# A change to a kernel

A Trainium2 kernel in raw Bass. Each change is traced through the code before it is run; then its result is given, and at the end why.

## The inputs

From the reference program:

~~~python
D_MODEL = 1024
BATCH = 1
SEQ = 512
DEPTH = 2
MEM_LEN = 256
Q_BLOCK = 128
MAX_GROUPS = 8
N_BRANCHES = 4
BRANCH_WIDTH = 256
MLA_HEADS = 4
MLA_NOPE = 64
MLA_ROPE = 32
MLA_V = 64
MLA_Q_RANK = 384
MLA_KV_RANK = 256
ROPE_THETA = 10000.0
SB_HEADS = 4
SB_HEAD_DIM = 64
FOX_HEADS = 4
FOX_HEAD_DIM = 64
MEM_HEADS = 4
MEM_HEAD_DIM = 64
MERGE_RANK = 128
RMS_EPS = 1e-6
LN_EPS = 1e-5
DEEPNORM_ALPHA = (2 * DEPTH) ** 0.25
DEEPNORM_BETA = (8 * DEPTH) ** -0.25
IN_SPLITS = (
    MLA_Q_RANK,
    MLA_KV_RANK,
    MLA_ROPE,
    3 * SB_HEADS * SB_HEAD_DIM,
    3 * FOX_HEADS * FOX_HEAD_DIM,
    FOX_HEADS,
    MEM_HEADS * MEM_HEAD_DIM,
    N_BRANCHES * BRANCH_WIDTH,
    MERGE_RANK,
)
IN_WIDTH = sum(IN_SPLITS)
HEAD_DIM = 64
GRID_W = 64
NQ_A = 4
NKV_A = 2
NQ_B = 4
NKV_B = 2
NH_C = 4
NQ_D = 4
NKV_D = 2
DIFF_DIM = HEAD_DIM // 2
BRANCH_W = 4 * HEAD_DIM
D_MIX = 4 * BRANCH_W
WINDOW = 128
NA_KH = 8
NA_KW = 16
EPS = 1e-6
NEG_INF = -1e30
_drawn_inputs = setup_inputs
def setup_inputs(seed=0):
    out = dict(first_inputs(seed))
    for name, value in second_inputs(seed + 1).items():
        if name != "x":
            out[name + "_2"] = value
    return out
def setup_inputs(seed=0):
    import zlib
    import numpy as np
    out = dict(_drawn_inputs(seed))
    spreads = {}
    factors = {'mem': 5.462,
     'mla_q_norm': 8.0,
     'mla_w_qb': 4.766,
     'mla_kv_norm': 8.0,
     'mla_w_kvb': 3.329,
     'fox_forget_bias': 3.524,
     'w_mem_kv': 5.187,
     'norm_g_2': 4.154,
     'qn_a_2': 8.0,
     'kn_a_2': 8.0,
     'sink_b_2': 8.0,
     'rpb_c_2': 8.0,
     'lam_q2_2': 4.734,
     'lam_k2_2': 8.0,
     'subln_d_2': 8.0,
     'final_g_2': 2.779}
    for name, (base, spread) in spreads.items():
        noise = np.random.default_rng([zlib.crc32(name.encode()), seed]).standard_normal(out[name].shape)
        drawn = base * np.exp(spread * noise) if base else spread * noise
        out[name] = __import__('jax').numpy.asarray(drawn.astype(out[name].dtype))
    for name, factor in factors.items():
        out[name] = (out[name] * factor).astype(out[name].dtype)
    return out
~~~

## The kernel

This version passes the check below. Parts that the changes do not touch are left out, as marked.

~~~python
import itertools
from contextlib import ExitStack
import numpy as np
import concourse.bass as bass
import concourse.mybir as mybir
F32 = mybir.dt.float32
F32R = mybir.dt.float32r
I32 = mybir.dt.int32
ALU = mybir.AluOpType
ACT = mybir.ActivationFunctionType
AXX = mybir.AxisListType.X
P = 128
S = 512
D = 1024
# ... lines 15 to 25 left out
    at = 0
    def put(name, a):
        nonlocal at
        a = np.asarray(a, np.float32)
        if a.shape[0] < P:
            a = np.concatenate([a, np.zeros((P - a.shape[0], a.shape[1]), np.float32)])
        CONST_COLS[name] = (at, at + a.shape[1])
        at += a.shape[1]
        parts.append(a)
# ... lines 35 to 91 left out
    def __init__(self, sem, step=1):
        self.sem, self.step, self.n, self.values = sem, step, 0, {}
    def mark(self, *keys, ends=()):
        self.n += self.step
        for k in keys:
            self.values[k] = self.n
        for use in ends:
            use.ended[self] = self.n
        return self.step
    def at(self, key):
        return self.values.get(key, 0)
class Counted:
    def then_inc(self, sem, n):
        return self
    def wait_ge(self, sem, n):
        return self
# ... lines 108 to 113 left out
class Waits:
    def __init__(self, e):
        self.e, self.seen = e, {}
    def wait_ge(self, signal, value):
        if self.seen.get(signal, 0) < value:
            self.seen[signal] = value
            self.e.wait_ge(signal.sem, value)
class Use:
    def __init__(self, slot, before):
        self.slot, self.before, self.ended = slot, before, {}
# ... lines 124 to 138 left out
def give(*uses):
    for u in uses:
        u.slot.busy, u.slot.since = False, next(GIVEN)
class Step:
    def __init__(self, kind, **at):
# ... lines 144 to 150 stand in the diff
        return 0, 2
    if br in ("mla", "sb", "fox"):
        return 0, i + 1
    if br == "B":
# ... lines 155 to 183 left out
def weights_in_order():
    out = []
    for l in range(2):
        for name, c0, n in (("mq", 2212, 256), ("g3", 3236, 256)):
            out.append((name, 8, n, l, c0))
# ... lines 189 to 193 left out
                                               ("fq", 1440), ("fk", 1696), ("fv", 1952))]
        out.append(("mr", 8, 128, l, 3492))
        out += [("mga", 9, 128, l, 128 * m) for m in range(8)]
# ... lines 197 to 203 stand in the diff
        out += [("wo2a", 6, 256, l, 256 * m) for m in range(4)]
        out.append(("wo2b", 2, D, l, 0))
    return out
WEIGHTS = weights_in_order()
# ... lines 208 to 210 left out
def plan(known):
    steps, measured, table = [], {}, [None]
    def put(kind, **at):
        sets = FUNCTIONS.get(kind)
        if sets and table[0] not in sets:
            table[0] = sets[0]
            steps.append(Step("set", name=sets[0]))
        if kind == "table" and at["n"] == 12:
            table[0] = LOGS
        steps.append(Step(kind, **at))
        return steps[-1]
    banks = [Slot(i) for i in range(8)]
    ALL, G, OB = Ring(banks), Ring(banks[0:3]), Ring(banks[7:8])
    GR, AT = [ALL], Ring(banks[3:7])
# ... lines 225 to 257 left out
    def wdone(j):
        last = next(s for s in reversed(steps) if s.kind == "mm" and s["j"] == j)
# ... lines 260 to 267 left out
    def gemm(mode, j, c0, c1, act, ks, n=S, tile=0, b=None, off=0, start=True):
        if b is None:
            b = GR[0].take()
        yield from pieces(ks, start=start, mode=mode, j=j, c0=c0, c1=c1, act=act, n=n, tile=tile, b=b, off=off)
        return b
    def drain(g):
        while True:
            try:
                next(g)
            except StopIteration as e:
                return e.value
    def run(g):
        last = None
        for x in g:
            if x is not None:
                last = x
        return last
    def features(ep, i, src=()):
# ... lines 286 to 308 left out
    def attention(l, br, front, finish):
# ... lines 310 to 346 left out
        before, late = None, None
# ... lines 348 to 373 left out
    def softmax_front(l, br, c, i, sm, rt):
# ... lines 375 to 396 left out
    def out_gated(u, yc):
        def f(l, br, c, ob):
            ta = TA.take()
            put("out", l=l, br=br, c=c, b=ob, ta=ta, u=u, yc=yc)
            give(ta)
        return [u], f
# ... lines 403 to 405 left out
    def rest_of(g):
        while step(g) is not None:
            pass
    def alongside(tag, main, fill, tail=iter(())):
        GR[0], AT.slots = (Ring(banks[0:2]), banks[2:7]) if tag[0] == "D" else (G, banks[3:7])
# ... lines 411 to 442 left out
    def finish_main(tail):
        rest_of(tail)
        GR[0] = ALL
# ... lines 446 to 639 left out
    for l in range(2):
# ... lines 641 to 648 left out
        box = {}
        tail = alongside(f"mem{l}", attention(l, "mem", softmax_front, out_gated(u, 6)), mla_proj(l, box))
        u_before, u, box = u, box["u"], {}
        def then(tail, *uses, f=None):
            yield from tail
            give(*uses)
            if f:
                f()
# ... lines 657 to 662 left out
        tail = then(tail, u_before, f=(lambda: put("mkreload")) if l == 0 else None)
        tail = alongside(f"mla{l}", attention(l, "mla", softmax_front, out_gated(u, 0)), sb_proj(), tail)
        u_before, u, box = u, box["u"], {}
        tail = alongside(f"sb{l}", attention(l, "sb", stick_front, out_gated(u, 2)), fox_proj(l, box), then(tail, u_before))
        u_before, u = u, box["u"]
        tail = then(tail, u_before)
        tail = alongside(f"fox{l}", attention(l, "fox", softmax_front, out_gated(u, 4)), merge_most(l), tail)
# ... lines 670 to 673 left out
        for m in range(8):
            if m % 4 == 0:
                w = wnext("mgb")
            drain(merge_term(l, m, 2, w, 0, 128 * (m % 4), False))
# ... lines 678 to 700 left out
        for m in range(4):
            w = wnext("wo")
            for i in range(4):
                b = drain(gemm("tok", w, 0, 256, ("m", l), range(8), tile=i))
# ... lines 705 to 713 left out
    def project(l, br, box):
# ... lines 715 to 751 left out
        for n in range(3):
# ... lines 753 to 755 left out
            c0 = 128 * (n % 2)
# ... lines 757 to 775 left out
    def out_partial(l):
        for m in range(4):
            w = wnext("wo2a")
            for i in range(4):
                b = yield from gemm("tok", w, 0, 256, ("y2", l), range(6), tile=i)
                put("acc", l=l, m=m, i=i, b=b)
                give(b)
                yield
            wdone(w)
    for l in range(2):
        box, tail = {}, iter(())
        run(project(l, "A", box))
# ... lines 788 to 793 stand in the diff
            def scaled():
                held.append(GR[0].take())
                put("dsquares", l=l, c=c, b=held[0], ta=ta)
# ... lines 797 to 800 left out
            def gated():
                put("dsplit", l=l, c=c, ta=ta)
                give(ta)
# ... lines 804 to 841 stand in the diff
                put("xstore2", l=l, i=i, x=X[i])
            put("rms1", ep=3 + l, i=i, x0=X0)
            yield
            put("rms2", ep=3 + l, i=i)
            done.add(i)
            yield
            if l:
# ... lines 849 to 855 stand in the diff
            late.append(last_tile(i))
            advance_all(late)
        wdone(first["w"])
        if l == 0:
            def last_features(i):
                while i not in done:
# ... lines 862 to 872 left out
def bcast(src, l, n, p=P):
    row = src[l:l + 1, 0:n]
    return bass.AP(row.tensor, row.offset, [[0, p], [1, n]])
def rows(src):
    return src.rearrange("(k p) c -> p k c", p=P)
# ... lines 878 to 881 left out
def build(nc, ctx, a, out):
    def sb(name, shape, dt=F32):
        return ctx.enter_context(nc.sbuf_tensor(name, shape, dt))
    cst = sb("cst", [P, CONSTS.shape[1]])
    xh, xl = sb("xh", [P, 8, S], F32R), sb("xl", [P, 8, S], F32R)
    yh, yl = sb("yh", [P, 8, S], F32R), sb("yl", [P, 8, S], F32R)
    wr = sb("wr", [P, 2, 2048])
    wh, wl = sb("wh", [P, 2, 2048], F32R), sb("wl", [P, 2, 2048], F32R)
    setA = sb("setA", [P, 5120])
    setB = sb("setB", [P, 4096])
# ... lines 892 to 898 stand in the diff
    small = sb("small", [P, 3, 32])
    fwh, fwl = sb("fwh", [P, 8, 36], F32R), sb("fwl", [P, 8, 36], F32R)
    mrh, mrl = sb("mrh", [P, S], F32R), sb("mrl", [P, S], F32R)
    lam, sub, qna8, nsink = sb("lam", [P, 2]), sb("sub", [P, 2]), sb("qna8", [P, 2]), sb("nsink", [P, 2, 4])
    ls = sb("ls", [P, 4])
    stats = sb("stats", [P, 4, 36])
    banks = [ctx.enter_context(nc.psum_tensor(f"pb{i}", [P, S], F32)) for i in range(8)]
    def C(name, p0=0, p1=P):
# ... lines 907 to 926 left out
    zrow = setA[0:60, 2560:2816].rearrange("p (l c) -> p l c", l=2)
    lamt = setA[:, 2816:3072].rearrange("p (l f c) -> p l f c", l=2, f=4)
    pos_i = setA[0:96, 0:512].bitcast(I32)
    pos, ang, kk, red = (setA[0:96, 512 * i:512 * (i + 1)] for i in (1, 2, 3, 4))
    cos1, sin1 = tabs[0:96, 0, :], tabs[0:96, 1, :]
    tbf = tbias[:, :, :].rearrange("p a c -> p (a c)")
    mk = tbf[:, 0:512].rearrange("p (c s) -> p c s", c=2)
    mv = tbf[:, 512:1024].rearrange("p (c s) -> p c s", c=2)
    kp = setB[0:96, 3584:4096]
# ... lines 936 to 942 stand in the diff
              setA[:, 4096:5120].rearrange("p (t c) -> p t c", t=4))
    def narrow(reg, v0):
        return (reg[:, 0:1024].rearrange("p (c s) -> p c s", c=2), reg[:, 1024:2048].rearrange("p (c s) -> p c s", c=2),
                reg[:, v0:v0 + 1024].rearrange("p (t c) -> p t c", t=4))
    def paired(reg):
# ... lines 948 to 955 stand in the diff
    def pcol(name, k=0, p0=0, p1=P, n=1):
        c0 = names[name] + k
        return par[p0:p1, c0:c0 + n]
# ... lines 959 to 964 left out
        return nc.dram_tensor(name, (S, D), F32, kind="Internal").ap().rearrange("(t p) c -> p t c", p=P)
# ... lines 966 to 968 left out
    XS = [a["x"][0].rearrange("(t p) c -> p t c", p=P), scratch("x1"), scratch("x2"), scratch("x3"), outs]
    def signal(name, step=1):
        return Signal(ctx.enter_context(nc.semaphore(name)), step)
    feat, gemm, logit, turned, heado, aux = (signal(n) for n in ("feat", "gemm", "logit", "turned", "heado", "aux"))
    w_hi, a_hi, a_copy, a_att, a_turn, a_fn = (signal(n) for n in ("w_hi", "a_hi", "a_copy", "a_att", "a_turn", "a_fn"))
    w_lo, a_lo, v_copy, v_att, v_turn, v_fn = (signal(n) for n in ("w_lo", "a_lo", "v_copy", "v_att", "v_turn", "v_fn"))
    w_lo2, y_lo, p_fn = (signal(n) for n in ("w_lo2", "y_lo", "p_fn"))
    (d_cst, d_tail, d_mem, d_pos, d_par, d_lam, d_z, d_spread, d_mkvout, d_mkvin, d_fox, d_res, d_store, d_tab) = (
        signal(n, 16) for n in ("d_cst", "d_tail", "d_mem", "d_pos", "d_par", "d_lam", "d_z", "d_spread", "d_mkvout",
                                "d_mkvin", "d_fox", "d_res", "d_store", "d_tab"))
    d_x = [signal(f"d_x{i}", 16) for i in range(4)]
    d_w = [signal(f"d_w{i}", 16) for i in range(2)]
    d_bias = [signal(f"d_bias{i}", 16) for i in range(4)]
    SIGNALS = [feat, gemm, logit, turned, heado, aux, w_hi, a_hi, a_copy, a_att, a_turn, a_fn, w_lo, a_lo, v_copy, v_att,
               v_turn, v_fn, w_lo2, y_lo, p_fn, d_cst, d_tail, d_mem, d_pos, d_par, d_lam, d_z, d_spread, d_mkvout,
               d_mkvin, d_fox, d_res, d_store, d_tab, *d_x, *d_w, *d_bias]
    def weights(j, lo=False):
        _, kc, n = WEIGHTS[j][0:3]
        return (wl if lo else wh)[:, j % 2, 0:kc * n].rearrange("p (k c) -> p k c", k=kc)
    def n_chunks(j):
        return -(-WEIGHTS[j][1] * WEIGHTS[j][2] // 512)
    def pieces_of(j):
        name, kc, n, l, c0 = WEIGHTS[j]
        m = c0 // n
# ... lines 993 to 1009 stand in the diff
                return [((0, 8), (0, n), rows(src[:, c0:c0 + n]), (0, P))]
            return [((0, 8), (64 * k, 64 * k + 64), rows(src[:, c0 + 64 * h:c0 + 64 * h + 64]), (0, P))
                    for k, h in enumerate((0, 2, 1, 3))]
        if name in ("mga", "mgb"):
            up = a["w_merge_up"][l].rearrange("p (n c) -> p n c", n=4)
            c, ns = slice(c0, c0 + n), MERGE_FIRST if name == "mga" else (2,)
            return ([((3 * k, 3 * k + 2), (0, n), rows(a["w_branch"][l, b][:, c]), (0, P)) for k, b in enumerate(ns)] +
                    [((3 * k + 2, 3 * k + 3), (0, n), up[:, b:b + 1, c], (0, P)) for k, b in enumerate(ns)])
        src = (a["w_mem_kv"] if name.startswith("mkv") else a["mla_w_qb"] if name == "qb" else
               a["mla_w_kvb"] if name == "kvb" else a["w_out"] if name == "wo" else a["w_in"])[l]
        return [((0, kc), (0, n), rows(src[:, c0:c0 + n]), (0, P))]
    FIRST2 = next(j for j, x in enumerate(WEIGHTS) if x[0] == "Ag")
    LAST_READ = {}
    for s in STEPS:
        if s.kind == "mm":
            LAST_READ[s["act"][0:2]] = s["b"]
    def tensor_program(e):
        w = Waits(e)
        def weights_ready(j, upto):
            c = (upto - 1) // 512
# ... lines 1030 to 1036 stand in the diff
            elif what == "mem":
                w.wait_ge(a_lo, a_lo.at(("feat", "mem", 1, 1)))
            elif what == "nq":
                w.wait_ge(y_lo, y_lo.at(("normed", act[1], 2)))
            elif what == "nkv":
                w.wait_ge(y_lo, y_lo.at(("normed", act[1], 4)))
            elif what == "mr":
                w.wait_ge(a_lo, a_lo.at(("mergeup", act[1])))
            elif what == "y":
                w.wait_ge(y_lo, y_lo.at(("out", act[1], "fox" if act[2] == 2 else "sb", 1)))
# ... lines 1047 to 1055 stand in the diff
                if l == 0:
                    w.wait_ge(a_copy, a_copy.at(("mkv", 0, 0, 1)))
                    w.wait_ge(v_copy, v_copy.at(("mkv", 0, 1, 1)))
                else:
                    w.wait_ge(d_mkvin, d_mkvin.at("v"))
            elif br == "mla":
                w.wait_ge(v_fn, v_fn.at(("rope1", l, 4)))
                w.wait_ge(a_copy, a_copy.at(("mlav", l, 3)))
            elif br in PAIRED:
                w.wait_ge(v_fn, v_fn.at(("paired", l, br, 2)))
# ... lines 1066 to 1071 left out
        for s in STEPS:
# ... lines 1073 to 1075 left out
            elif k == "feat":
                ep, i, half, b = s["ep"], s["i"], s["half"], s["b"]
                if ep == 0:
                    w.wait_ge(d_x[i], d_x[i].at("x"))
                    src = xres[:, i, :]
                elif ep == "mem":
                    w.wait_ge(d_mem, d_mem.at("mem"))
# ... lines 1083 to 1092 left out
                for q in range(4):
                    c = 128 * (4 * half + q)
                    t = e.transpose(bank(b)[:, 128 * q:128 * q + 128], src[:, c:c + 128], C("ident"))
                t.then_inc(feat.sem, feat.mark(b, ("feat", ep, i, half), ends=s["src"]))
            elif k == "mm":
                j, b, mode, n, tile = s["j"], s["b"], s["mode"], s["n"], s["tile"]
                c0, c1, act = s["c0"], s["c1"], s["act"]
# ... lines 1100 to 1113 stand in the diff
                        r = q + (3 if act[0] == "nkv" else 0)
                        ps = bank(b)[0:c1 - c0, 0:n]
                        lh, ll, rh, rl = h_[:, q, c0:c1], l_[:, q, c0:c1], ah[:, r, 0:n], al[:, r, 0:n]
                    elif mode == "up":
                        ps = bank(b)
                        lh, ll, rh, rl = h_[:, q, c0:c1], l_[:, q, c0:c1], mrh[:, :], mrl[:, :]
# ... lines 1120 to 1197 left out
            elif k == "pv":
# ... lines 1199 to 1211 left out
                t.then_inc(heado.sem, heado.mark(b, *([("heado", l, br, c)] if ih else []), ends=s["t"]))
            elif k == "squares":
                b = s["b"]
                w.wait_ge(d_tail, d_tail.at("tail"))
# ... lines 1216 to 1221 left out
            elif k == "rope1":
                h, b = s["h"], s["b"]
                w.wait_ge(d_tail, d_tail.at("tail"))
# ... lines 1225 to 1258 left out
    def scalar_program(e):
# ... lines 1260 to 1262 left out
        for s in STEPS:
# ... lines 1264 to 1268 left out
            elif k == "cast":
                j, c = s["j"], s["c"]
                c0, c1 = 512 * c, min(512 * c + 512, WEIGHTS[j][1] * WEIGHTS[j][2])
                w.wait_ge(d_w[j % 2], d_w[j % 2].at(j))
# ... lines 1273 to 1341 left out
            elif k == "rroot":
# ... lines 1343 to 1345 left out
                act(tm(s["tm"]), bank(s["b"]), ACT.Ln, 1.0 / s["dim"], C("eps6")).then_inc(a_fn.sem, a_fn.mark())
                w.wait_ge(a_fn, a_fn.n)
                act(tm(s["tm"]), tm(s["tm"]), ACT.Exp, -0.5).then_inc(a_fn.sem, a_fn.mark(("root", s["tm"])))
            elif k == "normed":
                for n in s["grp"]:
                    w.wait_ge(v_fn, v_fn.at(("normed", s["l"], n)))
                    if s["l"]:
                        w.wait_ge(gemm, gemm.at(LAST_READ["y", 0]))
                    else:
                        w.wait_ge(gemm, gemm.at(LAST_READ["mem",]))
                    e.copy(yh[:, n, :], raw(n)).then_inc(a_hi.sem, a_hi.mark(("normed", s["l"], n)))
# ... lines 1357 to 1369 left out
            elif k == "foxsplit":
                w.wait_ge(d_fox, d_fox.at(s["l"]))
                if s["l"]:
                    w.wait_ge(gemm, gemm.at(("fox", 0)))
                src = tm(s["tm"])[:, 0:288].rearrange("p (k c) -> p k c", k=8)
                e.copy(fwh[:, :, :], src).then_inc(a_hi.sem, a_hi.mark(("foxsplit", s["l"])))
            elif k == "foxgate":
# ... lines 1377 to 1384 left out
                act(e_, e_, ACT.Ln, bias=C("one", 0, 36)).then_inc(a_fn.sem, a_fn.mark(("foxgate", s["l"])))
            elif k == "mergeup":
                w.wait_ge(gemm, gemm.at(s["b"]))
                if s["l"]:
                    w.wait_ge(gemm, gemm.at(LAST_READ["y", 0]))
                e.copy(mrh[:, :], bank(s["b"])).then_inc(a_hi.sem, a_hi.mark(("mergeup", s["l"])))
# ... lines 1391 to 1396 left out
            elif k == "xload":
# ... lines 1398 to 1401 left out
                w.wait_ge(heado, heado.at(("heado", l, "fox", 1)))
                w.wait_ge(d_store, d_store.at(("x", l)))
                e.dma_start(xres, XS[l]).then_inc(d_res.sem, d_res.mark())
                if l:
                    e.dma_start(grow, bcast(a["norm_g_2"], 0, D)).then_inc(d_res.sem, d_res.mark())
                e.dma_start(lnp[:, 0, :], bcast(a["ln_gain"], l, D)).then_inc(d_res.sem, d_res.mark())
                e.dma_start(lnp[:, 1, :], bcast(a["ln_bias"], l, D)).then_inc(d_res.sem, d_res.mark(("ln", l)))
            elif k == "merged":
                l, m = s["l"], s["m"]
                w.wait_ge(gemm, gemm.at(LAST_READ["x", l]))
                w.wait_ge(v_fn, v_fn.at(("macc", l, m)))
                w.wait_ge(p_fn, p_fn.at(("macc", l, m)))
                e.mul(xh[:, m, :], macc[:, m, :], 0.5).then_inc(a_hi.sem, a_hi.mark(("merged", l, m)))
            elif k == "norm_x":
                l, i, st = s["l"], s["i"], stats[:, s["i"], :]
                if s["n"] == 0:
                    w.wait_ge(v_fn, v_fn.at(("aggr", l, i)))
                    act(st[:, 26:27], st[:, 25:26], ACT.Ln, 1.0, C("eps5")).then_inc(a_fn.sem, a_fn.mark())
# ... lines 1420 to 1425 left out
            elif k == "rms1":
# ... lines 1427 to 1439 left out
                act(st[:, 32:33], st[:, 30:31], ACT.Ln, 1.0 / D, C("eps6")).then_inc(a_fn.sem, a_fn.mark())
# ... lines 1441 to 1486 left out
            elif k == "turn" and s["half"]:
# ... lines 1488 to 1492 left out
                t = e.copy(turns(t_)[:, lo:hi, 128 * i:128 * i + 128],
                           bank(b)[:, 0:128 * (hi - lo)].rearrange("p (j c) -> p j c", c=128))
                t.then_inc(a_turn.sem, a_turn.mark((t_, i), ends=(b,)))
            elif k == "out":
                l, br, c = s["l"], s["br"], s["c"]
                w.wait_ge(v_fn, v_fn.at(("gated", s["ta"])))
                if br == "mem":
                    w.wait_ge(gemm, gemm.at(LAST_READ["y", 0] if l else LAST_READ["mem",]))
# ... lines 1501 to 1507 stand in the diff
                for g, v in s["sq"].free():
                    w.wait_ge(g, v)
                t = act(tm(s["sq"]), bank(s["b"]), ACT.Square)
                t.then_inc(a_fn.sem, a_fn.mark(("square", s["sq"]), ends=(s["b"],)))
            elif k == "qnormed":
                w.wait_ge(aux, aux.at(s["b"]))
                x = tm(s["sq"])
                act(x, bank(s["b"]), ACT.Ln, 1.0 / 64, C("eps6")).then_inc(a_fn.sem, a_fn.mark())
                w.wait_ge(a_fn, a_fn.n)
                act(x, x, ACT.Exp, -0.5).then_inc(a_fn.sem, a_fn.mark(("root", s["sq"])))
            elif k == "vcopy":
                w.wait_ge(gemm, gemm.at(s["b"]))
                for g, v in s["tm"].free():
                    w.wait_ge(g, v)
                t = e.copy(tm(s["tm"]), bank(s["b"]))
# ... lines 1523 to 1534 stand in the diff
                w.wait_ge(v_fn, v_fn.at(("dout", s["l"], s["c"])))
                for g, v in s["ta"].free():
                    w.wait_ge(g, v)
                act(tm(s["ta"]), tmpz[:, :], ACT.Square).then_inc(a_fn.sem, a_fn.mark(("square", s["ta"])))
            elif k == "dsquares":
                w.wait_ge(aux, aux.at(s["b"]))
                x = tm(s["ta"])
                act(x, bank(s["b"]), ACT.Ln, 1.0 / 64, C("eps6")).then_inc(a_fn.sem, a_fn.mark())
                w.wait_ge(a_fn, a_fn.n)
                act(x, x, ACT.Exp, -0.5).then_inc(a_fn.sem, a_fn.mark(("root", s["ta"])))
# ... lines 1545 to 1552 stand in the diff
            x = nwt[:, :]
            for g, n in tn.free():
                w.wait_ge(g, n)
# ... lines 1556 to 1579 left out
        for s in STEPS:
# ... lines 1581 to 1584 left out
            elif k == "cast" and s["c"] % 2 == 0:
                j, c = s["j"], s["c"]
                c0, c1 = 512 * c, min(512 * c + 512, WEIGHTS[j][1] * WEIGHTS[j][2])
# ... lines 1588 to 1590 left out
            elif k == "feat":
                ep, i, half, b = s["ep"], s["i"], s["half"], s["b"]
                w.wait_ge(a_hi, a_hi.at(b))
# ... lines 1594 to 1596 left out
                t.then_inc(a_lo.sem, a_lo.mark(("feat", ep, i, half), ends=(b,)))
            elif k == "table":
                n = s["n"]
                magic = float(1.5 * 2 ** 23)
                if n == 0:
# ... lines 1602 to 1604 left out
                    e.tensor_scalar(ang, pos, C("invf", 0, 96), None, ALU.mult).then_inc(v_fn.sem, v_fn.mark())
                w.wait_ge(v_fn, v_fn.n)
                if n < 12:
                    period = TWO_PI * (1 << 22, 1 << 11, 1)[n // 4]
                    if n % 4 == 0:
# ... lines 1610 to 1612 left out
                        e.tensor_scalar(kk, kk, magic, None, ALU.subtract).then_inc(v_fn.sem, v_fn.mark())
# ... lines 1614 to 1625 left out
            elif k == "lambdas":
# ... lines 1627 to 1636 left out
                for l in range(2):
                    li = 0.8 - 0.6 * float(np.exp(-0.3 * l))
                    x, one = lam[:, l:l + 1], slice(l, l + 1)
                    e.tensor_tensor(x, ls[:, 2 * l:2 * l + 1], ls[:, 2 * l + 1:2 * l + 2], ALU.subtract).then_inc(
# ... lines 1641 to 1647 left out
            elif k == "head" and s["part"] == "q":
# ... lines 1649 to 1651 left out
                if br in BEFORE:
                    w.wait_ge(heado, heado.at(("heado", l, BEFORE[br], 1)))
                if br == "sb":
                    w.wait_ge(y_lo, y_lo.at(("normed", l, 4)))
# ... lines 1656 to 1664 left out
            elif k == "value" and s["i"] % 2 == 0:
                l, br, i, b = s["l"], s["br"], s["i"], s["b"]
                w.wait_ge(gemm, gemm.at(b))
                w.wait_ge(heado, heado.at(("heado", l, BEFORE[br], 1)))
# ... lines 1669 to 1718 left out
                        t = e.tensor_tensor(QKV["mla"][1][64:96, q, :], src[64:96, :], t2[64:96, :], ALU.add)
                        t.then_inc(v_fn.sem, v_fn.mark(("rope1", l, h), ends=(s["tm"],)))
                else:
                    t = e.tensor_tensor(QKV["mla"][0][0:96, h - 1, :], src, t2, ALU.add)
# ... lines 1723 to 1789 left out
            elif k == "norm_x":
# ... lines 1791 to 1800 left out
                elif n == 2:
                    w.wait_ge(a_fn, a_fn.at(("lnapplied", l, i)))
                    w.wait_ge(d_res, d_res.at(("ln", l)))
# ... lines 1804 to 1807 left out
            elif k == "rms2":
# ... lines 1809 to 1811 left out
                w.wait_ge(d_res, d_res.at(("ln", 1) if ep == 2 else ("grow", ep - 3)))
# ... lines 1813 to 1815 left out
            elif k == "qk":
# ... lines 1817 to 1821 left out
                for half, (b, p) in enumerate(zip(s["b"], s["e"])):
# ... lines 1823 to 1838 left out
                    e.tensor_tensor_reduce(probs(p)[:, 0:n], ps, m, -SCALE.get(br, 1.0), least, ALU.add, ALU.min, nm).then_inc(
# ... lines 1840 to 1886 left out
                    t = e.scalar_tensor_tensor(d[:, dg], mask_cols("after", 384, 512), 1.0, d[:, dg], ALU.is_lt, ALU.mult)
# ... lines 1888 to 1900 left out
            elif k == "rturn":
                l, c, b, x = s["l"], s["c"], s["b"], s["u"]
                w.wait_ge(aux, aux.at(b))
                if s["br"] == "D":
                    if c:
                        w.wait_ge(a_hi, a_hi.at(("dsplit", l, c - 1)))
                        w.wait_ge(a_lo, a_lo.at(("dsplit", l, c - 1)))
# ... lines 1908 to 1912 left out
            elif k == "out":
                l, br, c, b, ta = s["l"], s["br"], s["c"], s["b"], s["ta"]
                w.wait_ge(heado, heado.at(b))
                for g, v in ta.free():
                    w.wait_ge(g, v)
                w.wait_ge(v_fn, v_fn.at(("gate", s["u"]) if br == "sb" else ("scaled", l, br, c)))
# ... lines 1919 to 1931 left out
            elif k == "rope2":
# ... lines 1933 to 1935 left out
                dst = src if br == "A" else k_ if n == 2 else q_[:, n, :]
# ... lines 1937 to 1939 left out
                w.wait_ge(d_tab, d_tab.at((l, br)))
                e.tensor_tensor(t2, bank(b), tabs[:, 1, :], ALU.mult).then_inc(v_fn.sem, v_fn.mark(ends=(b,)))
                e.tensor_tensor(src, src, tabs[:, 0, :], ALU.mult).then_inc(v_fn.sem, v_fn.mark(("turned", l, br, n)))
                w.wait_ge(v_fn, v_fn.n)
# ... lines 1944 to 1950 stand in the diff
            elif k == "qnormed":
                l, n, x, src = s["l"], s["n"], tm(s["sq"]), tm(s["src"])
                q_, k_, _ = QKV["A"]
# ... lines 1954 to 1957 left out
                t.then_inc(v_fn.sem, v_fn.mark(("paired", l, "A", n), ends=(s["sq"], s["src"])))
            elif k == "vturn":
                l, br, b = s["l"], s["br"], s["b"]
                w.wait_ge(feat, feat.at(b))
                if br in BEFORE:
                    w.wait_ge(heado, heado.at(("heado", l, BEFORE[br], 1)))
                t = e.tensor_copy(QKV[br][2], bank(b).rearrange("p (t c) -> p t c", t=4))
                t.then_inc(v_copy.sem, v_copy.mark(("vturn", l, br), ends=(b,)))
            elif k == "acc":
                l, m, i, b = s["l"], s["m"], s["i"], s["b"]
                w.wait_ge(gemm, gemm.at(b))
                w.wait_ge(d_res, d_res.at(("acc", l)))
                x = xacc[:, i, 256 * m:256 * m + 256]
                t = e.tensor_tensor(x, x, bank(b)[:, 0:256], ALU.add)
                t.then_inc(v_fn.sem, v_fn.mark(("acc", l, i), ends=(b,)))
            elif k == "dout":
                l, c, b = s["l"], s["c"], s["b"]
                w.wait_ge(heado, heado.at(b))
                w.wait_ge(v_fn, v_fn.at(("scaled", l, "D", c)))
                t = e.tensor_tensor(tmpz[:, :], bank(b), tmpz[:, :], ALU.mult)
                t.then_inc(v_fn.sem, v_fn.mark(("dout", l, c), ends=(b,)))
            elif k == "dgate":
# ... lines 1980 to 1984 left out
                t.then_inc(v_fn.sem, v_fn.mark(("dgate", l, c), ends=(s["u"],)))
# ... lines 1986 to 1989 left out
            elif k == "dsplit":
                l, c = s["l"], s["c"]
                w.wait_ge(v_fn, v_fn.at(("dnewton", s["ta"])))
                w.wait_ge(v_fn, v_fn.at(("dgate", l, c)))
# ... lines 1994 to 2000 stand in the diff
                c = slice(512 * m, 512 * m + 512)
                w.wait_ge(gemm, gemm.at(b))
                w.wait_ge(v_fn, v_fn.at(("acc", l, i)))
                for g, v in s["x"].free():
                    w.wait_ge(g, v)
                t = e.tensor_tensor(xres[:, i, c], xacc[:, i, c], bank(b), ALU.add)
                t.then_inc(v_fn.sem, v_fn.mark(("sum", l, i, m), ends=(b,)))
    def gpsimd_program(e):
        w = Waits(e)
        def own():
            w.wait_ge(w_lo2, w_lo2.n)
            w.wait_ge(y_lo, y_lo.n)
            w.wait_ge(p_fn, p_fn.n)
        for s in STEPS:
# ... lines 2015 to 2018 left out
            elif k == "cast" and s["c"] % 2:
                j, c = s["j"], s["c"]
                c0, c1 = 512 * c, min(512 * c + 512, WEIGHTS[j][1] * WEIGHTS[j][2])
# ... lines 2022 to 2025 left out
            elif k == "zeros":
                l = s["l"]
                own()
                w.wait_ge(heado, heado.at(("heado", l, "mla", 1)))
                e.memset(QKV["fox"][0], 0.0).then_inc(p_fn.sem, p_fn.mark())
                w.wait_ge(p_fn, p_fn.n)
                e.memset(QKV["fox"][1], 0.0).then_inc(p_fn.sem, p_fn.mark(("zeros", l)))
            elif k == "normed":
                l = s["l"]
                for n in s["grp"]:
                    own()
                    w.wait_ge(a_hi, a_hi.at(("normed", l, n)))
                    t = e.tensor_tensor(yl[:, n, :], raw(n), yh[:, n, :].bitcast(F32), ALU.subtract)
                    t.then_inc(y_lo.sem, y_lo.mark(("normed", l, n)))
            elif k == "out":
# ... lines 2041 to 2043 left out
                w.wait_ge(a_hi, a_hi.at(("out", l, br, c)))
                t = e.tensor_tensor(yl[:, n, :], tm(ta), yh[:, n, :].bitcast(F32), ALU.subtract)
                t.then_inc(y_lo.sem, y_lo.mark(("out", l, br, c), ends=(ta,)))
# ... lines 2047 to 2060 left out
            elif k == "bias":
                l, h = s["l"], s["h"]
                own()
                w.wait_ge(d_bias[h], d_bias[h].at((l, h)))
# ... lines 2065 to 2067 left out
    def sync_program(e):
        w = Waits(e)
        def param(name, n, src, p0=0, p1=P):
            t = e.dma_start(par[p0:p1, names[name]:names[name] + n], src, allow_slow_non_contiguous=True)
            t.then_inc(d_par.sem, d_par.mark("par"))
        for s in STEPS:
            k = s.kind
            if k == "begin":
                t = e.dma_start(cst[:, 0:n_head], a["consts"][:, 0:n_head])
                t.then_inc(d_cst.sem, d_cst.mark("head"))
                for i in range(4):
                    t = e.dma_start(xres[:, i, :], a["x"][0][128 * i:128 * i + 128, :])
                    t.then_inc(d_x[i].sem, d_x[i].mark("x"))
            elif k == "load":
# ... lines 2082 to 2089 left out
                for (k0, k1), (c0, c1), src, (p0, p1) in pieces_of(j):
                    e.dma_start(v[p0:p1, k0:k1, c0:c1], src).then_inc(g.sem, g.mark(j))
            elif k == "begin2":
                e.dma_start(pos_i, bcast(a["positions"], 0, S, 96)).then_inc(d_pos.sem, d_pos.mark("pos"))
# ... lines 2094 to 2111 left out
                e.dma_start(cst[:, n_head:], a["consts"][:, n_head:]).then_inc(d_tail.sem, d_tail.mark("tail"))
                t = e.dma_start(memt, a["mem"][0].rearrange("(t p) c -> p t c", p=P))
                t.then_inc(d_mem.sem, d_mem.mark("mem"))
# ... lines 2115 to 2118 left out
            elif k == "mkreload":
                w.wait_ge(heado, heado.at(("heado", 0, "mem", 1)))
                w.wait_ge(d_mkvout, d_mkvout.at("mkv"))
                e.dma_start(tbf[:, 0:512], mkv_scr[0]).then_inc(d_mkvin.sem, d_mkvin.mark())
                e.dma_start(tbf[:, 512:1024], mkv_scr[1]).then_inc(d_mkvin.sem, d_mkvin.mark("v"))
            elif k == "foxw":
# ... lines 2125 to 2127 left out
                for p0 in (0, 32):
                    t = e.dma_start(dst[:, :, p0:p0 + 4], rows(a["w_in"][l][:, 2208:2212]), allow_slow_non_contiguous=True)
                    t.then_inc(d_fox.sem, d_fox.mark(l))
            elif k == "xstore":
# ... lines 2132 to 2135 left out
                t.then_inc(d_store.sem, d_store.mark(("x", l + 1), ends=(x,)))
            elif k == "xstore2":
# ... lines 2138 to 2140 left out
                t.then_inc(d_store.sem, d_store.mark(("x", l + 3), ends=(x,)))
            elif k == "tabs":
                l, br = s["l"], s["br"]
                if br == "A":
                    w.wait_ge(v_fn, v_fn.at(("turned", 0, "D", 2) if l else ("rope1", 1, 4)))
                else:
                    w.wait_ge(v_fn, v_fn.at(("turned", l, "A" if br == "B" else "B", 2)))
                for q in range(2):
                    t = e.dma_start(tabs[:, q, :], a["tables"][ROT[br][1] + q])
                    t.then_inc(d_tab.sem, d_tab.mark((l, br)))
            elif k == "bias":
                l, h, g = s["l"], s["h"], d_bias[s["h"]]
                w.wait_ge(d_spread, d_spread.at("z"))
                w.wait_ge(heado, heado.at(("heado", 1, "mem", 1)))
                w.wait_ge(feat, feat.at(("feat", 2 + l, 3, 1)))
                if l:
                    w.wait_ge(v_att, v_att.at(("masked", 0, "C", 1)))
# ... lines 2158 to 2206 left out
~~~

## The check

Each version is built for the chip and then run in the instruction-level simulator with its race detector on. The run must end, and the outputs must be finite and agree with the reference within bounds. A version can fail by a data race, a semaphore race, a deadlock, NaN or inf, wrong values, a read of memory that it has not written, or a refusal by the build. The simulator fills memory that was never written with NaN and refuses most reads of bytes that still belong to an earlier tile.

## Change 1, to the kernel above

~~~diff
--- before.py
+++ after.py
@@ -144,7 +144,7 @@
         self.kind, self.a = kind, at
     def __getitem__(self, k):
         return self.a[k]
-BEFORE = {"sb": "mem", "fox": "mla", "C": "A", "D": "B"}
+BEFORE = {"sb": "mem", "fox": "mla", "D": "A", "C": "B"}
 PAIRED = ("A", "B", "D")
 def keys_of(br, i):
     if br == "mem":
@@ -197,7 +197,7 @@
         out += [("mgb", 3, 512, l, 512 * m) for m in range(2)]
         out += [("wo", 8, 256, l, 256 * m) for m in range(4)]
     for l in range(2):
-        for br, o in (("A", 0), ("B", 768), ("C", 1536), ("D", 2560)):
+        for br, o in (("A", 0), ("B", 768), ("D", 2560), ("C", 1536)):
             names = ["q", "k", "v", "g"] if br == "C" else ["q", "kv", "g"]
             for i in [len(names) - 1] + list(range(len(names) - 1)):
                 out.append((br + names[i], 8, 256, l, o + 256 * i))
@@ -788,6 +788,8 @@
         first = {}
         def out_diff(l, br, c, ob):
             put("dout", l=l, c=c, b=ob)
+            if c:
+                put("accload", l=l)
             ta = TA.take()
             put("dgate", l=l, c=c, u=u, ta=ta)
             held = []
@@ -804,38 +806,28 @@
             return [nothing, scaled, corrected, gated]
         def part(i, m, k, b=None):
             fresh = b is None
-            return drain(gemm("tok2", first["w"], 512 * m, 512 * m + 512, ("yd", l, k), (k,), tile=i, b=b, start=fresh))
-        for n, br in enumerate("ABCD"):
+            return drain(gemm("tok2", first["w"], 512 * m, 512 * m + 512, ("yc", l, k), (k,), tile=i, b=b, start=fresh))
+        for n, br in enumerate("ABDC"):
             u = box["u"]
             box = {}
-            fill = project(l, "ABCD"[n + 1], box) if br != "D" else out_partial(l)
+            fill = project(l, "ABDC"[n + 1], box) if br != "C" else out_partial(l)
             if br == "B":
                 for h in range(4):
                     put("bias", l=l, h=h)
             if br == "D":
                 att = attention(l, br, diff_front, ([u], out_diff))
             else:
-                att = attention(l, br, softmax_front, out_gated(u, 2 * n))
+                att = attention(l, br, softmax_front, out_gated(u, {"A": 0, "B": 2, "C": 6}[br]))
             tail = alongside(f"{br}{l}", att, fill, tail)
-            if br != "D":
-                def then(tail, u=u, br=br):
-                    yield from tail
-                    give(u)
-                    if br == "C":
-                        put("accload", l=l)
-                tail = then(tail)
-        last = len(steps)
-        while not any(s.kind == "dgate" and s["c"] == 1 for s in steps[last:]):
-            next(tail)
+            def then(tail, u=u, br=br):
+                yield from tail
+                give(u)
+                if br == "D":
+                    put("growload", l=l)
+            tail = then(tail)
+        finish_main(tail)
         first["w"] = wnext("wo2b")
-        GR[0] = ALL
-        for i in range(3):
-            for m in range(2):
-                first[i, m] = part(i, m, 0)
-        rest_of(tail)
-        give(u)
         X0, X = [ER.take() for _ in range(4)], [TT.take() for _ in range(4)]
-        put("growload", l=l)
         late, done = [], set()
         def last_tile(i):
             if l == 0:
@@ -849,7 +841,7 @@
                 put("xstore2", l=l, i=i, x=X[i])
         for i in range(4):
             for m in range(2):
-                b = first.get((i, m)) or part(i, m, 0)
+                b = part(i, m, 0)
                 part(i, m, 1, b)
                 put("sum", l=l, i=i, m=m, b=b, x=X[i])
                 give(b)
@@ -892,7 +884,7 @@
     u = sb("u", [P, 2, 2, S])
     prob = sb("prob", [P, 3, 2048])
     tmp = sb("tmp", [P, 6, S])
-    tmpz, nwt = sb("tmpz", [P, S]), sb("nwt", [P, S])
+    scr = sb("scr", [P, 2 * S])
     tbias = sb("tbias", [P, 2, 896])
     tabs = sb("tabs", [P, 2, S])
     par = sb("par", [P, 32])
@@ -936,7 +928,7 @@
     macc = setB[:, :].rearrange("p (m s) -> p m s", m=8)
     xacc = setA[:, 0:4 * D].rearrange("p (t c) -> p t c", t=4)
     lnp = setA[:, 0:2 * D].rearrange("p (g c) -> p g c", g=2)
-    grow = setA[:, 4 * D:5 * D]
+    tmpz, nwt, grow = scr[:, 0:S], scr[:, S:2 * S], scr[:, :]
     def raw(n):
         return setB[:, 1024 + 512 * n:1536 + 512 * n]
     wide_a = (setA[:, 0:2048].rearrange("p (c s) -> p c s", c=4), setA[:, 2048:4096].rearrange("p (c s) -> p c s", c=4),
@@ -948,8 +940,8 @@
         return (reg[:, 0:1024].rearrange("p (c s) -> p c s", c=2), reg[:, 1024:1536],
                 reg[:, 1536:2048].rearrange("p (t c) -> p t c", t=4))
     QKV = {"mem": (narrow(setB, 3072)[0], mk, mv), "mla": wide_a, "sb": narrow(setB, 3072), "fox": wide_a,
-           "A": paired(setA), "B": paired(setB), "C": narrow(setA, 2048), "D": paired(setB)}
-    biases = [setB[:, 2048 + 896 * h:2944 + 896 * h] if h < 2 else tbias[:, h - 2, :] for h in range(4)]
+           "A": paired(setA), "B": paired(setB), "C": narrow(setB, 2048), "D": paired(setA)}
+    biases = [setB[:, 3072:3968], setA[:, 4096:4992], tbias[:, 0, :], tbias[:, 1, :]]
     ROT = {"A": ("rot16", 0), "B": ("rot32", 2), "D": ("rot16", 4)}
     SCALE = {"mla": float(96 ** -0.5)}
     names = {}
@@ -993,17 +985,9 @@
         if j >= FIRST2 and name.startswith("wo2"):
             src = a["w_out_2"][l]
             if name == "wo2b":
-                return [((0, 2), (0, n), src[768 + 128 * s:896 + 128 * s, :].rearrange("(k p) c -> p k c", p=64),
-                         (64 * s, 64 * s + 64)) for s in range(2)]
-            out_ = []
-            for b in range(3):
-                blk = src[256 * b:256 * b + 256, c0:c0 + n]
-                if b == 2:
-                    out_.append(((4, 6), (0, n), rows(blk), (0, P)))
-                else:
-                    out_ += [((2 * b, 2 * b + 2), (0, n), blk[128 * s:128 * s + 128, :].rearrange("(k p) c -> p k c", p=64),
-                              (64 * s, 64 * s + 64)) for s in range(2)]
-            return out_
+                return [((0, 2), (0, n), rows(src[512:768, :]), (0, P))]
+            return [((2 * k, 2 * k + 2), (0, n), src[r + 128 * s:r + 128 * s + 128, c0:c0 + n].rearrange(
+                "(k p) c -> p k c", p=64), (64 * s, 64 * s + 64)) for k, r in enumerate((0, 256, 768)) for s in range(2)]
         if j >= FIRST2:
             src = a["w_in_2"][l]
             if name[0] == "C" or name.endswith("kv"):
@@ -1030,7 +1014,7 @@
             w.wait_ge(w_lo, w_lo.at((j, c - c % 2)))
             if c:
                 w.wait_ge(w_lo2, w_lo2.at((j, c - 1 + c % 2)))
-        def act_ready(act):
+        def act_ready(act, k):
             what = act[0]
             if what == "x":
                 w.wait_ge(a_lo, a_lo.at(("feat", act[1], 3, 1)))
@@ -1047,9 +1031,11 @@
             elif what == "m":
                 w.wait_ge(a_lo, a_lo.at(("merged", act[1], 7)))
             elif what == "y2":
-                w.wait_ge(y_lo, y_lo.at(("out", act[1], "C", 1)))
-            elif what == "yd":
-                w.wait_ge(a_lo, a_lo.at(("dsplit", act[1], act[2])))
+                w.wait_ge(y_lo, y_lo.at(("out", act[1], "B", 1)))
+                if k >= 4:
+                    w.wait_ge(a_lo, a_lo.at(("dsplit", act[1], k - 4)))
+            elif what == "yc":
+                w.wait_ge(y_lo, y_lo.at(("out", act[1], "C", act[2])))
         def heads_ready(l, br):
             if br == "mem":
                 w.wait_ge(v_copy, v_copy.at(("head", l, br, "q", 1)))
@@ -1100,14 +1086,14 @@
                 if s["first"]:
                     for g, v in b.free():
                         w.wait_ge(g, v)
-                act_ready(act)
+                act_ready(act, s["ks"][0])
                 if mode == "fox":
                     w.wait_ge(a_lo, a_lo.at(("foxsplit", act[1])))
                     h_, l_ = fwh, fwl
                 else:
                     h_, l_ = weights(j), weights(j, True)
                     weights_ready(j, s["ks"][-1] * WEIGHTS[j][2] + c1)
-                ah, al = (yh, yl) if act[0] in ("mem", "nq", "nkv", "y", "y2", "yd") else (xh, xl)
+                ah, al = (yh, yl) if act[0] in ("mem", "nq", "nkv", "y", "y2", "yc") else (xh, xl)
                 for q in s["ks"]:
                     tl = slice(128 * tile, 128 * tile + 128)
                     if mode in ("fm", "fox"):
@@ -1501,7 +1487,7 @@
                 elif br in ("mla", "sb", "fox"):
                     w.wait_ge(gemm, gemm.at(LAST_READ["nkv", l]))
                 else:
-                    w.wait_ge(gemm, gemm.at(LAST_READ["yd", 0] if l else LAST_READ["y", 1]))
+                    w.wait_ge(gemm, gemm.at(LAST_READ["yc", 0] if l else LAST_READ["y", 1]))
                 e.copy(yh[:, s["yc"] + c, :], tm(s["ta"])).then_inc(a_hi.sem, a_hi.mark(("out", l, br, c)))
             elif k == "pair" and s["br"] == "A":
                 w.wait_ge(v_copy, v_copy.at(("pair", s["tm"])))
@@ -1523,12 +1509,13 @@
                 t.then_inc(a_copy.sem, a_copy.mark(("vcopy", s["tm"]), ends=(s["b"],)))
             elif k == "accload":
                 l = s["l"]
-                w.wait_ge(heado, heado.at(("heado", l, "C", 1)))
+                w.wait_ge(heado, heado.at(("heado", l, "D", 1)))
                 w.wait_ge(d_store, d_store.at(("x", 2 + l)))
                 e.dma_start(xacc, XS[2 + l]).then_inc(d_res.sem, d_res.mark(("acc", l)))
             elif k == "growload":
                 l = s["l"]
-                w.wait_ge(heado, heado.at(("heado", l, "C", 1)))
+                w.wait_ge(v_fn, v_fn.at(("dgated", l, 1)))
+                w.wait_ge(a_lo, a_lo.at(("dsplit", l, 1)))
                 src = bcast(a["norm_g_2"], 1, D) if l == 0 else bcast(a["final_g_2"].unsqueeze(0), 0, D)
                 e.dma_start(grow, src).then_inc(d_res.sem, d_res.mark(("grow", l)))
             elif k == "dgate":
@@ -1545,8 +1532,8 @@
             elif k == "dsplit":
                 l, c = s["l"], s["c"]
                 w.wait_ge(v_fn, v_fn.at(("dgated", l, c)))
-                w.wait_ge(gemm, gemm.at(LAST_READ["yd", 0] if l else LAST_READ["y", 1]))
-                e.copy(yh[:, 6 + c, :], tmpz[:, :]).then_inc(a_hi.sem, a_hi.mark(("dsplit", l, c)))
+                w.wait_ge(gemm, gemm.at(LAST_READ["yc", 0] if l else LAST_READ["y", 1]))
+                e.copy(yh[:, 4 + c, :], tmpz[:, :]).then_inc(a_hi.sem, a_hi.mark(("dsplit", l, c)))
     def vector_program(e):
         w = Waits(e)
         def newton_wide(o, v, dim, tn, *key):
@@ -1944,7 +1931,7 @@
                 if br == "B":
                     w.wait_ge(feat, feat.at(("feat", 2 + l, 3, 1)))
                 elif br == "D":
-                    w.wait_ge(heado, heado.at(("heado", l, "B", 1)))
+                    w.wait_ge(heado, heado.at(("heado", l, "A", 1)))
                 ends = (s["tm"],) if br == "A" else (s["tm"], s["src"])
                 t = e.tensor_tensor(dst, src, t2, ALU.add)
                 t.then_inc(v_fn.sem, v_fn.mark(*([] if br == "A" else [("paired", l, br, n)]), ends=ends))
@@ -1994,7 +1981,7 @@
                 z = tmpz[:, :]
                 e.tensor_tensor(z, z, tm(s["ta"]), ALU.mult).then_inc(v_fn.sem, v_fn.mark(("dgated", l, c), ends=(s["ta"],)))
                 w.wait_ge(a_hi, a_hi.at(("dsplit", l, c)))
-                t = e.tensor_tensor(yl[:, 6 + c, :], z, yh[:, 6 + c, :].bitcast(F32), ALU.subtract)
+                t = e.tensor_tensor(yl[:, 4 + c, :], z, yh[:, 4 + c, :].bitcast(F32), ALU.subtract)
                 t.then_inc(a_lo.sem, a_lo.mark(("dsplit", l, c)))
             elif k == "sum":
                 l, i, m, b = s["l"], s["i"], s["m"], s["b"]
~~~

### Trace

1. The diff, hunk by hunk.
   - `BEFORE`: D now follows A, and C follows B.
   - `WEIGHTS`: the order becomes A, B, D, C.
   - `out_diff`: `accload` is put after the second `dout`.
   - Loop: runs "ABDC". `then` wraps every branch and puts `growload` after D's tail. `finish_main` replaces the early parts. The old final `growload` goes.
   - SBUF: `tmpz` and `nwt` become halves of `scr`, and `grow` is all of `scr`.
   - QKV: C moves to setB, D to setA. Biases 0 and 1 move to setB 3072:3968 and setA 4096:4992.
   - `wo2a`/`wo2b` rows and the `y2`/`yc` waits change. D goes to y slots 4,5 and C to 6,7.
   - `accload` and `growload` get other waits. `rope2` of D waits for A.

2. Row mapping of the output weights. `wo2a` pairs k blocks 0,1 with rows 0:256, 2,3 with 256:512 and 4,5 with 768:1024, each split into halves of 64 partitions. D's old `wo2b` used the same 64-partition split on rows 768:1024. `wo2b` now uses `rows(src[512:768, :])`, C's former layout. `out_gated` gives C `yc` 6, and `tok2` reads weight block k against activation `("yc", l, k)`. D's split writes `yh[:, 4 + c, :]` and `yl[:, 4 + c, :]`. The numbers agree.

3. Space. `scr` is 1024 fp32 per partition, and the two old buffers were 512 each, so there is no growth.

4. Does C in setB meet B or a bias? C holds 0:1024, 1024:2048 and 2048:3072. Bias 0 starts at 3072, so they are disjoint. B's keys and values lie below 2048. The printed `head` and `value` steps wait for `("heado", l, BEFORE[br], 1)`, which is now B's. D holds setA 0:2048 after A, and `rope2` and `vturn` wait for A's last heads. Bias 1 begins at setA 4096, while `xacc` ends at 4096. Closed for the printed accesses.

5. Does `accload` overwrite D? It writes setA 0:4096. It waits `heado.at(("heado", l, "D", 1))`, which is marked on the last pv of D. The score matmuls consumed the queries and keys before that, and pv the values. A's readers are earlier still. The bytes are protected.

6. Does `growload` overwrite `tmpz` or `nwt` in use? It waits for `dgated` c=1, which follows `dnewton`, and for `a_lo` of `dsplit` c=1. The vector engine issues that split only after `a_hi` of the same split. The last reads of `tmpz` are therefore complete. The next layer's A projection needs features that come after `rms2`, so its Newton use is later. The first-half `grow` load waits for fox's last heads, after the MLA norms. The bytes are protected here too.

7. Does the tensor queue wait for D's split before its own squares work? Each `y2` matmul waits on `("dsplit", l, k - 4)` only when `s["ks"][0] >= 4`. The body of `pieces` is left out, so whether k=5 can share a piece with k=4 is open. `alongside` is left out as well, so the placing of D's four tail stages against `out_partial` is open. Neither supports a verdict.

8. Semaphore `d_res` carries three kinds of load. In one layer of the second half, let its value before `accload` be N. `accload` marks `("acc", l)` = N+16, and `growload` marks `("grow", l)` = N+32. The vector engine's `acc` step waits `w.wait_ge(d_res, d_res.at(("acc", l)))`, that is N+16. The question is whether `growload` can contribute to N+16.

9. Before the change, `growload` came after D's complete tail, and `out_partial` was the fill of D's attention. The first vector `acc` had its d_res wait in that fill. The scalar queue had passed `w.wait_ge(v_fn, v_fn.at(("dgated", l, c)))` for c=1 before issuing `growload`. The vector queue's program order put the first `acc` before that increment. The N+16 wait had therefore been met before the second load started.

10. After the change, `out_partial` fills C's attention. The first `acc` (m=0, i=0) needs ks 0 to 5, so it uses D's activation slots 4 and 5. Slot 5 exists only after `dsplit` c=1. The N+16 wait in `acc` therefore belongs after that split in the intended dataflow. `growload` is put when D's tail ends, right after `dsplit` c=1. It waits only `dgated` c=1 and `a_lo` of `dsplit` c=1, both earlier than the first `acc`.

11. Is completion of `accload` ordered before the issue of `growload`? On the scalar queue, between the two, the printed waits concern `v_fn`, `a_lo`, `aux` and `gemm` for D's tail. None is on `d_res`. None of those signals implies that `accload` landed: the printed steps of the D tail do not wait on `d_res`, and the first `acc`, which does, comes only after `dsplit` c=1. Sharing the scalar queue does not help. The Trainium skill's page "DMA: Bandwidth & Descriptors" says completion is not FIFO per issuing engine. It also warns that two DMAs in flight on one semaphore can let a wait pass on the later one's early engine increments.

12. Example in layer 0. `accload` moves 128 × 4096 × 4 bytes = 2 MiB, and `growload` fills 128 × 1024 × 4 bytes = 512 KiB. With both in flight, d_res can reach N+16 as 10 increments from `accload` and 6 from `growload`. `acc` would then read and add to an `xacc` only partly landed. The same holds in layer 1. The wait is one that different increments can meet.

13. Other shared semaphores. The three or four loads of `xload` are waited for only at their total, `("ln", l)`. `d_tab` and `d_mkvin` likewise wait for the total. The intermediate wait at `("acc", l)` is the only printed one that the change exposes.

14. Weighing. Weight rows, y slots and buffer reuse are consistent in the printed code. The hidden piece grouping could add an unordered read, and the hidden interleaving could add a deadlock, but neither is shown. The d_res fault follows from printed lines and needs no rare timing to be detectable. The forecast is that the race detector reports a semaphore race on `d_res` between the `acc` wait and the increments of `growload`.

Verdict before the run: it fails with a semaphore race (chance of passing: 17 in 100).

### Result

The version failed with a semaphore race.

~~~text
SemaphoreRace: DVE (I-11933) waits for semaphore $132 d_res >= 128, which can be met by Activation (I-14621) (incremented it to 128) and also by Activation (I-14637) (incremented it to 144): on hardware the wait may pass after either.
~~~

## Trying a fix

Steps 8 to 12 found it. After 48 + 64 = 112 from `xload`, I-14621 is layer 0's `accload` (128), I-14637 its `growload` (144), and the DVE wait is `acc`. One scalar wait for `("acc", l)` orders the second load without another semaphore.

~~~diff
--- before.py
+++ after.py
@@ -1517,4 +1517,5 @@
                 w.wait_ge(v_fn, v_fn.at(("dgated", l, 1)))
                 w.wait_ge(a_lo, a_lo.at(("dsplit", l, 1)))
+                w.wait_ge(d_res, d_res.at(("acc", l)))
                 src = bcast(a["norm_g_2"], 1, D) if l == 0 else bcast(a["final_g_2"].unsqueeze(0), 0, D)
                 e.dma_start(grow, src).then_inc(d_res.sem, d_res.mark(("grow", l)))
~~~

The increment to 144 now follows every increment that made 128, so the `acc` wait cannot be met by it; layer 1 gets the same order. The scalar queue waits only for a DMA it issued earlier, so no cycle arises, and no space or count changes. The left-out grouping in `pieces` remains the main risk: a piece holding k=4 and k=5 would wait only for the first split. Chance of passing: 79 in 100.

The patched version passed the check.

The pass confirms that the added wait removes the `d_res` race. It does not test the layer 1 order alone, and the patched version was not run on a chip. The patch cures the fault and gives up the overlap of the two loads; the scalar queue also stands at that wait. A semaphore used by `accload` and `acc` alone would remove the race and keep the overlap. The forecast's remark on `pieces` guesses at left-out lines.

## Why change 1 failed

The deciding rule is that a DMA's increment which a wait did not count, beside another DMA's which it did, is safe only when it is ordered after the wait or after the increments that the wait counted. The skill page on DMA adds that completion is not FIFO per issuing engine.

Before the change, `out_partial` filled D's attention, and `growload` followed D's tail. That likely placed the first `acc` wait earlier; the interleaving lines are left out. A chip could add to stale `xacc`; not run.

The trace in hindsight. The forecast was right. Steps 8, 10 and 11 decided it. Step 11 is false in its list, "the printed waits concern `v_fn`, `a_lo`, `aux` and `gemm`": `dsquares` also has `w.wait_ge(a_fn, a_fn.n)`, and `dgate` waits on whatever `s["ta"].free()` returns. Neither orders `accload`, which ends no `TA` use. The sizes in step 12, 2 MiB and 512 KiB, recount correctly, as does the 10 + 6 split; its layer 1 claim follows from the same lines but is not in the message. Steps 9 and 10 rest partly on the left-out interleaving in `alongside`. Step 7 left piece grouping and stage placement open; the failure does not settle them, but the patched version keeps those lines and passes in the simulator.

To carry over. When a reorder moves a DMA or its consumer, list every DMA that increments the same semaphore and check that each intermediate wait is passed, or its load landed, before the next one is issued.
